# A change to a kernel

A Trainium2 kernel in raw Bass. Each change is traced through the code before it is run; then its result is given, and at the end why.

## The inputs

From the reference program:

~~~python
D_MODEL = 1024
BATCH = 1
SEQ = 2048
DEPTH = 2
GRID_W = 64
CTX_LEN = 256
N_MIXERS = 2
N_A = (DEPTH + 1) // 2
N_B = DEPTH // 2
N_HEADS = 8
NOPE_DIM = 128
ROPE_DIM = 64
V_DIM = 128
Q_LORA = 384
KV_LORA = 256
ATTN_W = N_HEADS * V_DIM
MLA_IN = Q_LORA + KV_LORA + ROPE_DIM + ATTN_W
ROPE_BASE = 10000.0
Q_BLOCK = 128
CONV_W = D_MODEL
CONV_K = 31
CONV_PAD = CONV_K // 2
EPS = 1e-6
kernel_name = "hybrid_mla_conformer_prefix_dit"
_drawn_inputs = setup_inputs
def setup_inputs(seed: int = 0) -> dict:
    key = jax.random.key(seed)
    ks = iter(jax.random.split(key, 32))
    f32 = jnp.float32
    def nrm(shape, scale):
        return jax.random.normal(next(ks), shape, f32) * scale
    d = D_MODEL
    return {
        "x": nrm((BATCH, SEQ, d), 1.0),
        "c": nrm((BATCH, d), 1.0),
        "ctx": nrm((BATCH, CTX_LEN, d), 1.0),
        "c_ctx": nrm((d,), 1.0),
        "w_mod": nrm((DEPTH, d, 3 * d), 0.3 * d ** -0.5),
        "b_mod": nrm((DEPTH, 3 * d), 0.01),
        "g_pre": 1.0 + nrm((DEPTH, d), 0.02),
        "g_post": 1.0 + nrm((DEPTH, d), 0.02),
        "mla_w_in": nrm((N_A, d, MLA_IN), d ** -0.5),
        "mla_g_q": 1.0 + nrm((N_A, Q_LORA), 0.02),
        "mla_w_uq": nrm((N_A, Q_LORA, N_HEADS * (NOPE_DIM + ROPE_DIM)), Q_LORA ** -0.5),
        "mla_g_kv": 1.0 + nrm((N_A, KV_LORA), 0.02),
        "mla_w_ukv": nrm((N_A, KV_LORA, N_HEADS * (NOPE_DIM + V_DIM)), KV_LORA ** -0.5),
        "mla_w_o": nrm((N_A, ATTN_W, d), ATTN_W ** -0.5),
        "cv_w_in": nrm((N_B, d, 3 * CONV_W), d ** -0.5),
        "cv_w_dw": nrm((N_B, CONV_K, 1, CONV_W), CONV_K ** -0.5),
        "cv_b_dw": nrm((N_B, CONV_W), 0.01),
        "cv_g_ln": 1.0 + nrm((N_B, CONV_W), 0.02),
        "cv_b_ln": nrm((N_B, CONV_W), 0.01),
        "cv_w_o": nrm((N_B, CONV_W, d), CONV_W ** -0.5),
    }
def setup_inputs(seed=0):
    import zlib
    import numpy as np
    out = dict(_drawn_inputs(seed))
    spreads = {}
    factors = {'ctx': 5.01,
     'c_ctx': 3.106,
     'b_mod': 3.262,
     'g_pre': 8.0,
     'g_post': 8.0,
     'mla_g_q': 8.0,
     'mla_g_kv': 8.0,
     'cv_b_dw': 46.778,
     'cv_g_ln': 35.909,
     'cv_b_ln': 64.0}
    for name, (base, spread) in spreads.items():
        noise = np.random.default_rng([zlib.crc32(name.encode()), seed]).standard_normal(out[name].shape)
        drawn = base * np.exp(spread * noise) if base else spread * noise
        out[name] = __import__('jax').numpy.asarray(drawn.astype(out[name].dtype))
    for name, factor in factors.items():
        out[name] = (out[name] * factor).astype(out[name].dtype)
    return out
~~~

## The kernel

This version passes the check below. Parts that the changes do not touch are left out, as marked.

~~~python
import itertools
from contextlib import ExitStack
import numpy as np
import concourse.bass as bass
from concourse import mybir
F32 = mybir.dt.float32
F32R = mybir.dt.float32r
ALU = mybir.AluOpType
ACT = mybir.ActivationFunctionType
AXX = mybir.AxisListType.X
P = 128
D = 1024
KD = D // P
SEQ, CTX = 2048, 256
TOK = SEQ + CTX
BLK = 512
NBLK = SEQ // BLK
HEADS, NOPE, ROPE, VDIM = 8, 128, 64, 128
QL, KVL = 384, 256
KQ, KKV = QL // P, KVL // P
CONV_K, PAD = 31, 15
PHASES = 8
CCH = P // PHASES
NCOL = SEQ // PHASES
# ... lines 25 to 28 left out
NKT = TOK // P
# ... lines 30 to 54 left out
def placed(nc, name, shape, dtype, at):
    with ExitStack() as st:
        if at:
            st.enter_context(nc.sbuf_tensor("to_" + name, [P, at // 4], F32))
        return st.enter_context(nc.sbuf_tensor(name, shape, dtype))
# ... lines 60 to 112 left out
def root_mean(nc, net, out, sums, n):
    return nc.scalar.activation(out, sums, ACT.Sqrt, scale=1.0 / n, bias=net.eps[:])
def split3(nc, out, whi, wlo, xhi, xlo, first, last):
    nc.tensor.matmul(out, whi, xhi, start=first, stop=False)
    nc.tensor.matmul(out, whi, xlo, start=False, stop=False)
    return nc.tensor.matmul(out, wlo, xhi, start=False, stop=last)
def scale_rows(nc, net, l, streams):
    scale = 3 * KD * l + KD
# ... lines 121 to 132 left out
def front(nc, net):
    R = BLK // P
# ... lines 135 to 165 left out
    with nc.cleanup_on_exit(), ExitStack() as st:
# ... lines 167 to 170 left out
        whi, wlo = sb("whi", [P, 3, D], F32R), sb("wlo", [P, 3, D], F32R)
        lat = sb("lat", [P, MR * D])
        rs = sb("rs", [P, 2, BLK])
# ... lines 174 to 194 left out
        ps = st.enter_context(nc.psum_tensor("fr_ps", [P, 4, BLK], F32))
        T = st.enter_context(nc.psum_tensor("fr_T", [P, 2, BLK], F32))
# ... lines 197 to 225 left out
        def parts(which):
            return {"kv": (KQ, KKV, BLK), "q": (0, KQ, BLK), "c": (KQ, KKV, CTX)}[which]
# ... lines 228 to 320 left out
        def _(pe):
            def transposes(b, k):
# ... lines 323 to 329 left out
                for r in range(tiles):
                    mm = nc.tensor.transpose(T[:, n % 2, r * P:(r + 1) * P], xt[:, r, k * P:(k + 1) * P], net.ident[:])
# ... lines 332 to 343 left out
            for g, (t, name) in enumerate(seq):
# ... lines 345 to 348 left out
                for o, (kind, i, e, w, ctx) in enumerate(outs[g], first_out[g]):
# ... lines 350 to 354 left out
                    if kind in ("R", "G", "C"):
                        hb = 0 if ctx else hs
                        for k in range(KD):
# ... lines 358 to 365 left out
                            mm = split3(nc, out, whi[:, ws, c], wlo[:, ws, c], hhi[hb][:, k, 0:w], hlo[hb][:, k, 0:w],
                                        k == 0, k == KD - 1)
                    elif kind == "val":
                        n = slice(i * P, (i + 1) * P)
                        for k in range(KKV):
                            c = slice(k * BLK, (k + 1) * BLK)
                            a, b = (chi[:, k, n], clo[:, k, n]) if ctx else (xhi[:, KV0 + k, n], xlo[:, KV0 + k, n])
                            mm = split3(nc, out, a, b, whi[:, ws, c], wlo[:, ws, c], k == 0, k == KKV - 1)
                    else:
                        kc, x0 = (KKV, KV0) if kind == "key" else (KQ, 0)
                        for k in range(kc):
                            c = slice((e * kc + k) * P, (e * kc + k + 1) * P)
                            a, b = (chi[:, k], clo[:, k]) if ctx else (xhi[:, x0 + k], xlo[:, x0 + k])
                            mm = split3(nc, out, whi[:, ws, c], wlo[:, ws, c], a, b, k == 0, k == kc - 1)
# ... lines 380 to 393 left out
        def _(act):
# ... lines 395 to 414 left out
            def modulated(b, k):
# ... lines 416 to 422 left out
                nc.scalar.activation(tmp[:, n % 2, 0:tiles * P], T[:, n % 2, 0:tiles * P], ACT.Identity,
                                     scale=amul[:, 0, k, s:s + 1], bias=mod[:, k, s:s + 1]).then_inc(s_h, 1)
# ... lines 425 to 534 left out
        def normalise(eng, r):
            return eng.tensor_scalar(xt[:, r], xt[:, r], rx[:, r:r + 1], None, ALU.mult)
        @block.vector
        def _(dve):
            def inverse(b):
                dve.wait_ge(s_rt, b + 1)
                r = rx[:, 0:hid[b][2]]
                nc.vector.reciprocal(r, r).then_inc(s_rx, 1)
                if b:
                    dve.wait_ge(s_rx, b + 1)
                    for r in by_vector(b):
                        normalise(nc.vector, r).then_inc(s_xv, 1)
# ... lines 547 to 694 left out
def attention(nc, net):
# ... lines 696 to 701 left out
    with nc.cleanup_on_exit(), ExitStack() as st:
        sb = lambda n, s, d=F32: st.enter_context(nc.sbuf_tensor("at_" + n, s, d))
        prob = sb("prob", [P, 2, QT, TOK])
        vhi, vlo = sb("vhi", [P, NKT, VDIM], F32R), sb("vlo", [P, NKT, VDIM], F32R)
# ... lines 706 to 725 left out
        S = st.enter_context(nc.psum_tensor("at_S", [P, NCHUNK, BLK], F32))
        T = st.enter_context(nc.psum_tensor("at_T", [P, 2, BLK], F32))
# ... lines 728 to 832 left out
        def _(pe):
# ... lines 834 to 852 left out
            def transposes(h, j, n):
# ... lines 854 to 866 left out
                if kt == "den":
                    pe.wait_ge(s_dg, b * QT + QT)
                    nc.tensor.matmul(out, ones[:], dghi[:, j % 2], start=True, stop=False)
                    mm = nc.tensor.matmul(out, ones[:], dglo[:, j % 2], start=False, stop=True)
                else:
                    if kt % (BLK // P) == 0:
                        pe.wait_ge(s_exp, b * (QT * NCHUNK) + ((QT - 1) * NCHUNK + kt // (BLK // P) + 1))
                    for i in range(QT):
                        mm = nc.tensor.transpose(out[:, i * P:(i + 1) * P], prob[:, j % 2, i, kt * P:(kt + 1) * P],
# ... lines 876 to 920 left out
            def step(h, j, n):
# ... lines 922 to 943 left out
        def _(act):
# ... lines 945 to 976 left out
            def high(h, j, n):
                b = index(h, j)
                act.wait_ge(s_tr, h * (SLOTS * NBH) + (n + SLOTS * j + 1))
                kt = slots[n]
                if kt == "den":
                    if not (isinstance(b, int) and b == 0):
                        act.wait_ge(s_gden, b)
                    dst = den[:]
                else:
                    if not (isinstance(b, int) and b == 0 and kt < 3):
                        act.wait_ge(s_mm, b * NKT + (kt - 2))
                    dst = pthi[:, kt % 3]
                nc.scalar.activation(dst, T[:, (n + SLOTS * j) % 2], ACT.Copy).then_inc(s_hi, 1)
                if isinstance(b, int) and b == HEADS * NBH - 1:
                    if n == min(W_HIGH):
                        act.wait_ge(s_tr, b * SLOTS)
                    if n in W_HIGH:
                        w_o0_high(nc, net, act, W_HIGH[n])
                    if n == O_HIGH:
                        heads_high(nc, net, act, 0)
# ... lines 997 to 1048 left out
        def _(dve):
# ... lines 1050 to 1079 left out
            def denominator(h, j, i):
# ... lines 1081 to 1091 left out
                nc.vector.tensor_scalar(dghi[:, j % 2, i * P:(i + 1) * P], net.ident[:], rl[:, i % 2:i % 2 + 1], None,
                                        ALU.mult).then_inc(s_dghi, 1)
            def low(h, j, n):
                kt = slots[n]
                if kt != "den":
                    dve.wait_ge(s_hi, h * (SLOTS * NBH) + (n + SLOTS * j + 1))
                    nc.vector.tensor_tensor(ptlo[:, kt % 3], T[:, (n + SLOTS * j) % 2], pthi[:, kt % 3].bitcast(F32),
                                            ALU.subtract).then_inc(s_lo, 1)
# ... lines 1100 to 1104 left out
            def output(h, j):
# ... lines 1106 to 1110 left out
                nc.vector.tensor_tensor(og[:, j % 2], O[:], gden[:], ALU.mult).then_inc(s_og, 1)
# ... lines 1112 to 1170 left out
            for l in range(2):
                gate = 3 * KD * l + 2 * KD
                nc.vector.tensor_tensor(gp[:, l * KD:(l + 1) * KD], net.mod[:, gate:gate + KD, 0], net.gpost[:, l],
                                        ALU.mult).then_inc(s_gp, 1)
# ... lines 1175 to 1178 left out
        def _(pool):
            def gate(h, j):
# ... lines 1181 to 1185 left out
                nc.gpsimd.tensor_tensor(gden[:], den[:], gst[:, j % 2], ALU.mult).then_inc(s_gden, 1)
# ... lines 1187 to 1196 left out
            def diagonal_low(h, j, i):
# ... lines 1198 to 1201 left out
                nc.gpsimd.tensor_tensor(dgx[:], net.ident[:], rl[:, i % 2:i % 2 + 1].to_broadcast([P, P]),
                                        ALU.mult).then_inc(s_dgx, 1)
                pool.wait_ge(s_dgx, t + 1)
                nc.gpsimd.tensor_tensor(dglo[:, j % 2, i * P:(i + 1) * P], dgx[:],
                                        dghi[:, j % 2, i * P:(i + 1) * P].bitcast(F32), ALU.subtract).then_inc(s_dg, 1)
# ... lines 1207 to 1225 left out
def attn_out(nc, net):
    W = 256
    TB = W // P
    NT = SEQ // P
    R = BLK // P
    W_HIGH, W_LOW = 7, 4
    with nc.cleanup_on_exit(), ExitStack() as st:
        sb = lambda n, s, at: placed(nc, "ao_" + n, s, F32, at)
        whi, wlo, ohi, olo = net.w0hi, net.w0lo, net.o_hi, net.o_lo
# ... lines 1235 to 1240 left out
        ps = st.enter_context(nc.psum_tensor("ao_ps", [P, 3, D], F32))
        T = st.enter_context(nc.psum_tensor("ao_T", [P, 2, BLK], F32))
        s_x, s_st, s_hst = net.sems("ao_x_in", 4), net.sems("ao_stored", 2), net.sems("ao_h_stored", 4)
        s_wlo, s_olo = net.s_w0lo, net.s_olo
        (s_gp, s_y, s_ss, s_rt, s_rs, s_tmp, s_x1, s_sx, s_rtx, s_rx, s_xn, s_T, s_h,
         s_Tl) = (net.sem("ao_" + n) for n in (
             "gp", "y", "ss", "rt", "rs", "tmp", "x1", "sx", "rtx", "rx", "xn", "T", "h",
# ... lines 1248 to 1250 left out
        L = NBLK - 1
        HK = KD // 2
        EARLY = HK + 1
# ... lines 1254 to 1260 left out
        def _(sp):
# ... lines 1262 to 1269 left out
            sp.dma_start(gp[:], net.gp_flat[0:1, :].to_broadcast([P, D])).then_inc(s_gp, 16)
            for n in range(4):
                load_x(n)
            for n in range(NT):
                if n % TB == 0 and n and n // TB + 1 < NT // TB:
                    p = n // TB + 1
                    sp.wait_ge(s_y, n)
                    j = p * W // BLK
# ... lines 1278 to 1282 left out
                for spot in ((n - 1, 1), (n, 0)):
                    t, ks = turned(*spot)
                    for k in ks:
# ... lines 1286 to 1295 left out
        def _(act):
            def stat(n):
                act.wait_ge(s_y, n + 1)
                if n:
                    act.wait_ge(s_sx, n)
                nc.scalar.activation(junk[:], ps[:, n % 3], ACT.Square, accum_out=ss[:, n:n + 1]).then_inc(s_ss, 1)
                act.wait_ge(s_ss, n + 1)
                root_mean(nc, net, rr[:, n:n + 1], ss[:, n:n + 1], D).then_inc(s_rt, 1)
            def stat_x1(n):
# ... lines 1305 to 1308 left out
                root_mean(nc, net, rx[:, n:n + 1], sx[:, n:n + 1], D).then_inc(s_rtx, 1)
            def modulated(t, k):
# ... lines 1311 to 1316 left out
                nc.scalar.activation(to, T[:, n % 2, 0:w], ACT.Identity, scale=amul[:, 1, k, 0:1],
# ... lines 1318 to 1321 left out
            for n in range(NT):
                if n % TB and n // TB and n // TB + 1 < NT // TB:
                    heads_high(nc, net, act, n // TB + 1)
                t, ks = turned(n, 0)
                for k in ks:
                    modulated(t, k)
                stat(n)
                t, ks = turned(n, 1) if n + 1 < NT else (L, range(EARLY))
                for k in ks:
# ... lines 1331 to 1335 left out
            for k in range(HK):
                nc.scalar.activation(hlast[:, k, BLK - P:BLK], ps[:, 1, k * P:(k + 1) * P], ACT.Identity,
                                     scale=amul[:, 1, k, 0:1], bias=mod[:, 3 * KD + k, 0:1])
        @block.vector
        def _(dve):
            def residual(n):
                dve.wait_ge(s_rt, n + 1)
                nc.vector.reciprocal(rr[:, n:n + 1], rr[:, n:n + 1]).then_inc(s_rs, 1)
                dve.wait_ge(s_rs, n + 1)
                nc.vector.scalar_tensor_tensor(out=tmp[:], in0=ps[:, n % 3], scalar=rr[:, n:n + 1], in1=gp[:],
                                               op0=ALU.mult, op1=ALU.mult).then_inc(s_tmp, 1)
# ... lines 1347 to 1351 left out
            def normalise(n):
                dve.wait_ge(s_rtx, n + 1)
                nc.vector.reciprocal(rx[:, n:n + 1], rx[:, n:n + 1]).then_inc(s_rx, 1)
                dve.wait_ge(s_rx, n + 1)
                if n >= 2 * R:
                    dve.wait_ge(s_T, (n // R - 1) * KD)
                nc.vector.tensor_scalar(xn[:, n % (2 * R)], ob[:, n % 2], rx[:, n:n + 1], None, ALU.mult).then_inc(s_xn, 1)
# ... lines 1359 to 1362 left out
            for n in range(NT):
# ... lines 1364 to 1366 left out
                normalise(n)
            dve.wait_ge(s_Tl, 2)
            for k in range(HK, KD):
                nc.vector.tensor_scalar(hlast[:, k, BLK - P:BLK], ps[:, 1, k * P:(k + 1) * P], amul[:, 1, k, 0:1],
                                        mod[:, 3 * KD + k, 0:1], ALU.mult, ALU.add)
        @block.tensor
        def _(pe):
            def transposes(t, k):
# ... lines 1375 to 1378 left out
                for r in range(width(t) // P):
                    mm = nc.tensor.transpose(T[:, n % 2, r * P:(r + 1) * P],
                                             xn[:, t % 2 * R + r, k * P:(k + 1) * P], net.ident[:])
                mm.then_inc(s_T, 1)
            for n in range(NT):
# ... lines 1384 to 1386 left out
                p, tok = n // TB % 2, slice((n % TB) * P, (n % TB + 1) * P)
                for h in range(2):
                    c = slice(h * BLK, (h + 1) * BLK)
                    for k in range(KD):
                        if n == 0 and h == 0:
                            pe.wait_ge(s_wlo, k + 1)
                        mm = split3(nc, ps[:, n % 3, c], ohi[:, p, k, tok], olo[:, p, k, tok],
                                    whi[:, k, c], wlo[:, k, c], k == 0, k == KD - 1)
                    if h == 1:
                        mm.then_inc(s_y, 1)
                    t, ks = turned(n, h)
                    for k in ks:
# ... lines 1399 to 1402 left out
            for half in range(2):
                for k in range(half * HK, (half + 1) * HK):
                    mm = nc.tensor.transpose(ps[:, 1, k * P:(k + 1) * P], xn[:, (NT - 1) % (2 * R), k * P:(k + 1) * P],
                                             net.ident[:])
                mm.then_inc(s_Tl, 1)
def conv_in(nc, net, hhi, hlo, z0, zs, qs):
    GROUPS = D // P
    CH = P // CCH
    with nc.cleanup_on_exit(), ExitStack() as st:
# ... lines 1412 to 1415 left out
        whi, wlo = sb("whi", [P, 3, D], F32R), sb("wlo", [P, 3, D], F32R)
# ... lines 1417 to 1428 left out
        ps = st.enter_context(nc.psum_tensor("ci_ps", [P, 8, BLK], F32))
# ... lines 1430 to 1432 left out
        (s_const, s_pad, s_taps, s_whi, s_wlo, s_ab, s_g, s_sig, s_mul, s_thi, s_tlo, s_uhi, s_ulo, s_bhi, s_blo, s_cv,
         s_z, s_zero, s_z0, s_d, s_zs, s_dsq, s_qs) = (net.sem("ci_" + n) for n in (
             "const", "pad", "taps", "whi", "wlo", "ab", "g", "sig", "mul", "thi", "tlo", "uhi", "ulo", "bhi", "blo",
# ... lines 1436 to 1449 left out
        def banded(t):
            return (t.rearrange("p (j f) -> p j f", j=OFFS).unsqueeze(2).to_broadcast([P, OFFS, CCH, PHASES]),
                    mask[:].unsqueeze(1).unsqueeze(3).to_broadcast([P, OFFS, CCH, PHASES]))
# ... lines 1453 to 1471 left out
        def _(sp):
            for b in range(NBLK - 1):
                for half in range(2):
                    k = slice(half * KD // 2, (half + 1) * KD // 2)
# ... lines 1476 to 1490 left out
            def store_z(g, q):
                sp.wait_ge(s_z, g * CH + (q + 1))
                sp.dma_start(net.z_chunks[bass.ds(g * CH + q, 1)].rearrange("a p n -> p (a n)"),
                             zb[:, q % 2]).then_inc(s_zst[q % 2], 16)
            def body(g, first, last):
# ... lines 1496 to 1498 left out
                for n in range(CH):
# ... lines 1500 to 1503 left out
                    if not last and n < 3:
                        sp.wait_ge(s_wlo, g * 3 + (n + 1))
# ... lines 1506 to 1532 left out
        def w_high(act, g, s, first):
# ... lines 1534 to 1539 left out
            nc.scalar.activation(whi[:, s], wst[:, s], ACT.Copy).then_inc(s_whi, 1)
        @block.scalar
        def _(act):
            def h_high(n):
                if n >= KD:
                    act.wait_ge(s_h[(n - KD) // 4], 16)
                nc.scalar.activation(h_tile(hhi, n), h_tile(raw_h, n), ACT.Copy).then_inc(s_hhi, 1)
# ... lines 1547 to 1556 left out
            def u_high(g, q):
# ... lines 1558 to 1560 left out
                nc.scalar.activation(uhi[:, q % 2, HALO:HALO + NCOL], raw[:, q % 4], ACT.Copy).then_inc(s_uhi, 1)
            def evict_z(g, q):
# ... lines 1563 to 1566 left out
                nc.scalar.activation(zb[:, q % 2], ps[:, 6 + q % 2, 0:NCOL], ACT.Identity,
                                     bias=bdw[:, bass.ds(g * CH + q, 1)]).then_inc(s_z, 1)
# ... lines 1569 to 1573 left out
            def gate(g, b):
                act.wait_ge(s_g, g * 4 + (b + 1))
                sigmoid(g, NBLK + b, ps[:, (8 + b) % 6], False)
            def body(g, first, last):
# ... lines 1578 to 1582 left out
                for n in range(CH):
# ... lines 1584 to 1591 left out
                    if n % 2 == 0:
                        act.wait_ge(s_ab, g * 8 + (n + 1))
                        sigmoid(g, n // 2, ps[:, n % 6], first)
# ... lines 1595 to 1607 left out
                nc.scalar.activation(thi[:], taps[:], ACT.Copy).then_inc(s_thi, 1)
                if not last:
                    for b in range(NBLK):
                        gate(g, b)
                else:
                    gate(g, 0)
                    u_high(g, 0)
                    u_high(g, 1)
                    for x in TAIL[1:]:
# ... lines 1617 to 1620 left out
                        else:
                            gate(g, int(x[1]))
# ... lines 1623 to 1625 left out
        def _(dve):
            def w_low(g, s):
                dve.wait_ge(s_whi, g * 3 + (s + 1))
                nc.vector.tensor_tensor(wlo[:, s], wst[:, s], whi[:, s].bitcast(F32), ALU.subtract).then_inc(s_wlo, 1)
            def product(g, n, dst, src, stored):
# ... lines 1631 to 1633 left out
                nc.vector.tensor_tensor(dst.rearrange("p s n -> p n s"), src.rearrange("p (n s) -> p n s", s=PHASES),
                                        sig[:, n % 2].rearrange("p (n s) -> p n s", s=PHASES),
                                        ALU.mult).then_inc(s_mul, 1)
# ... lines 1637 to 1639 left out
            def chunk_sums(g, q):
                n = g * CH + q
                dve.wait_ge(s_z, n + 1)
# ... lines 1643 to 1649 left out
                nc.vector.tensor_tensor(d[:], zb[:, q % 2], z0[:], ALU.subtract).then_inc(s_d, 1)
                dve.wait_ge(s_d, n + 1)
                nc.vector.tensor_tensor(zs[:], zs[:], d[:], ALU.add).then_inc(s_zs, 1)
            def band_and_low(g, q):
                if not isinstance(g, int) or g or q >= 2:
                    dve.wait_ge(s_cv, g * CH + (q - 1))
                nc.vector.tensor_tensor(bhi[:, q % 2], *banded(thi[:, q].bitcast(F32)), ALU.mult).then_inc(s_bhi, 1)
                dve.wait_ge(s_uhi, g * CH + (q + 1))
                nc.vector.tensor_tensor(ulo[:, q % 2, HALO:HALO + NCOL], raw[:, q % 4],
                                        uhi[:, q % 2, HALO:HALO + NCOL].bitcast(F32), ALU.subtract).then_inc(s_ulo, 1)
            def gate(g, b):
                product(g, NBLK + b, gb[:, b % 2], ps[:, (8 + b) % 6],
                        None if isinstance(g, int) and g == 0 and b < 2 else (s_gst[b % 2], g * 32 + 16 * (b // 2)))
            def h_low(n):
                dve.wait_ge(s_hhi, n + 1)
                nc.vector.tensor_tensor(h_tile(hlo, n), h_tile(raw_h, n), h_tile(hhi, n).bitcast(F32),
                                        ALU.subtract).then_inc(s_hlo, 1)
            def body(g, first, last):
# ... lines 1668 to 1671 left out
                for n in range(CH):
# ... lines 1673 to 1680 left out
                    if n % 2:
                        dve.wait_ge(s_ab, g * 8 + (n + 1))
                        product(g, b, ub[:, b % 2], ps[:, n % 6],
# ... lines 1684 to 1694 left out
                nc.vector.tensor_tensor(tlo[:], taps[:], thi[:].bitcast(F32), ALU.subtract).then_inc(s_tlo, 1)
                if not last:
                    for b in range(NBLK):
                        gate(g, b)
                else:
                    gate(g, 0)
                    band_and_low(g, 0)
                    band_and_low(g, 1)
                    for x in TAIL[1:]:
# ... lines 1704 to 1707 left out
                        else:
                            gate(g, int(x[1]))
# ... lines 1710 to 1722 left out
        def _(pe):
            def product(g, s, bank, b):
                for k in range(KD):
                    if isinstance(g, int) and g == 0 and s == B:
                        pe.wait_ge(s_hlo, (b + 1) % NBLK * KD + k + 1)
                    mm = split3(nc, ps[:, bank], whi[:, s, k * P:(k + 1) * P], wlo[:, s, k * P:(k + 1) * P],
                                hhi[:, home(b), k], hlo[:, home(b), k], k == 0, k == KD - 1)
                return mm
            def convolve(g, q):
# ... lines 1732 to 1734 left out
                if not isinstance(g, int) or g or q >= 2:
                    pe.wait_ge(s_z, g * CH + (q - 1))
                for j in range(OFFS):
                    w = [t[:, q % 2, j].rearrange("p c f -> p (c f)") for t in (bhi, blo)]
                    mm = split3(nc, ps[:, 6 + q % 2, 0:NCOL], w[0], w[1], uhi[:, q % 2, j:j + NCOL],
                                ulo[:, q % 2, j:j + NCOL], j == 0, j == OFFS - 1)
                mm.then_inc(s_cv, 1)
            def gate(g, b):
# ... lines 1743 to 1748 left out
            def body(g, first, last):
                for b in range(NBLK):
                    for s in (B, A):
                        n = 2 * b + s
                        if b == 0:
                            pe.wait_ge(s_wlo, g * 3 + (s + 1))
# ... lines 1755 to 1767 left out
                pe.wait_ge(s_wlo, g * 3 + 3)
                if not last:
                    for b in range(NBLK):
                        gate(g, b)
                else:
                    for x in TAIL:
                        if isinstance(x, int):
                            convolve(g, x)
                        else:
                            gate(g, int(x[1]))
            loop(pe, body)
        @block.gpsimd
        def _(pool):
            def bands(g):
                pool.wait_ge(s_tlo, g + 1)
                for q in range(CH):
                    if not isinstance(g, int) or g or q >= 2:
                        pool.wait_ge(s_cv, g * CH + (q - 1))
                    nc.gpsimd.tensor_tensor(blo[:, q % 2], *banded(tlo[:, q]), ALU.mult).then_inc(s_blo, 1)
# ... lines 1787 to 1790 left out
def conv_out(nc, net, z0, zs, qs):
    W = NCOL
    TB = W // P
    NB = SEQ // W
    HK = KD // 2
    PARTS = P // PHASES
    EACH = D // PARTS
    with nc.cleanup_on_exit(), ExitStack() as st:
        sb = lambda n, s, d=F32: st.enter_context(nc.sbuf_tensor("co_" + n, s, d))
        wlo, whi = (sb(n, [P, KD, D], F32R) for n in ("wlo", "whi"))
        z, gt = sb("z", [P, 2, KD, W]), sb("gt", [P, 2, KD, W])
        vhi, vlo = sb("vhi", [P, 2, KD, W], F32R), sb("vlo", [P, 2, KD, W], F32R)
# ... lines 1803 to 1805 left out
        same, pick = sb("same", [P, CCH, PHASES]), sb("pick", [P, PHASES, P])
        m, m2, dev = sb("m", [P, W]), sb("m2", [P, W]), sb("dev", [P, W])
        mu, rs = sb("mu", [P, 2, W]), sb("rs", [P, 2, W])
        v = sb("v", [P, KD, W])
# ... lines 1810 to 1815 left out
        ps = st.enter_context(nc.psum_tensor("co_ps", [P, 2, D], F32))
        pst = st.enter_context(nc.psum_tensor("co_stat", [P, 2, BLK], F32))
        pall = st.enter_context(nc.psum_tensor("co_all", [P, BLK], F32))
        s_z, s_gt = net.sems("co_z_in", 2), net.sems("co_gt_in", 2)
        s_x, s_st = net.sems("co_x_in", 2), net.sems("co_stored", 2)
        (s_const, s_whi, s_wlo, s_same, s_m, s_all, s_dev, s_m2, s_stat, s_mu, s_rt, s_rs, s_zc, s_zn, s_v, s_vg,
         s_vhi, s_vlo, s_y, s_ss, s_mr, s_rr, s_tmp, s_out) = (net.sem("co_" + n) for n in (
             "const", "whi", "wlo", "same", "m", "all", "dev", "m2", "stat", "mu", "rt", "rs", "zc", "zn", "v",
             "vg", "vhi", "vlo", "y", "ss", "mr", "rr", "tmp", "out"))
        block = st.enter_context(nc.Block())
        def parts(b):
            n = 2 if b == 0 else HK
            return [slice(k, k + n) for k in range(0, KD, n)]
        def before(b):
            return sum(len(parts(x)) for x in range(b))
        def load_zg(sp, b):
            for dst, src, sem in ((z, net.z_phases, s_z), (gt, net.gate1, s_gt)):
                for half in range(2):
                    g = slice(half * HK, (half + 1) * HK)
                    sp.dma_start(dst[:, b % 2, g], src[g, :, b].rearrange("g p n -> p g n")).then_inc(sem[b % 2], 16)
        def rows(dram, b, u):
            return dram.rearrange("(n s) d -> s n d", s=PHASES)[b, u * P:(u + 1) * P, :]
        @block.sync
        def _(sp):
            def load_x(b, u):
                sp.dma_start(xt[:, u], rows(net.x1, b, u)).then_inc(s_x[u], 16)
            load_zg(sp, 0)
            for dst, src in ((gln[:], net.g_ln), (bln[:], net.b_ln), (gp[:], net.gp_flat[1:2, :].to_broadcast([P, D]))):
# ... lines 1844 to 1847 left out
            for b in range(NB):
                if b + 2 < NB:
                    sp.wait_ge(s_vg, before(b + 1))
                    load_zg(sp, b + 2)
                for u in range(TB):
                    sp.wait_ge(s_out, b * TB + (u + 1))
                    sp.dma_start(rows(net.out, b, u), ob[:, u]).then_inc(s_st[u], 16)
                    if b + 1 < NB:
                        load_x(b + 1, u)
            for u in range(TB):
                sp.wait_ge(s_st[u], 16 * NB)
        @block.scalar
        def _(act):
            def mean_and_root(b):
# ... lines 1862 to 1869 stand in the diff
                for i, ks in enumerate(parts(b)):
                    if only not in (None, i):
                        continue
                    act.wait_ge(s_zn, before(b) + (i + 1))
                    for k in range(ks.start, ks.stop):
                        nc.scalar.activation(v[:, k], z[:, b % 2, k], ACT.Silu,
                                             scale=gln[:, k:k + 1], bias=bln[:, k:k + 1]).then_inc(s_v, 1)
            def high(b, only=None):
                if b >= 2:
                    act.wait_ge(s_y, TB * (b - 1))
                for i, k in enumerate(parts(b)):
                    if only not in (None, i):
                        continue
                    act.wait_ge(s_vg, before(b) + (i + 1))
                    nc.scalar.activation(vhi[:, b % 2, k], v[:, k], ACT.Copy).then_inc(s_vhi, 1)
            def stat(b, u):
                n = b * TB + u
                act.wait_ge(s_y, n + 1)
                if n:
                    act.wait_ge(s_ss, n)
                if n >= 2:
                    act.wait_ge(s_tmp, n - 1)
                nc.scalar.activation(junk[:], ps[:, u], ACT.Square, accum_out=ss[:, u:u + 1]).then_inc(s_ss, 1)
                act.wait_ge(s_ss, n + 1)
                root_mean(nc, net, rr[:, u:u + 1], ss[:, u:u + 1], D).then_inc(s_mr, 1)
            def weights_high(first, last):
# ... lines 1896 to 1914 stand in the diff
                if b + 1 < NB:
                    if b:
                        mean_and_root(b + 1)
                    swish(b + 1)
                    high(b + 1)
                stat(b, 0)
            stat(NB - 1, 1)
        @block.vector
        def _(dve):
            def centre(b):
                dve.wait_ge(s_mu, b + 1)
                dve.wait_ge(s_z[b % 2], 32 * (b // 2 + 1))
                for k in parts(b):
# ... lines 1928 to 1936 stand in the diff
                    nc.vector.tensor_tensor(z[:, b % 2, k], z[:, b % 2, k],
                                            rs[:, b % 2].unsqueeze(1).to_broadcast([P, k.stop - k.start, W]),
                                            ALU.mult).then_inc(s_zn, 1)
            def gate(b):
                dve.wait_ge(s_gt[b % 2], 32 * (b // 2 + 1))
                for k in parts(b):
                    dve.wait_ge(s_v, KD * b + k.stop)
                    nc.vector.tensor_tensor(v[:, k], v[:, k], gt[:, b % 2, k], ALU.mult).then_inc(s_vg, 1)
            def low(b):
                for i, k in enumerate(parts(b)):
                    dve.wait_ge(s_vhi, before(b) + (i + 1))
                    nc.vector.tensor_tensor(vlo[:, b % 2, k], v[:, k], vhi[:, b % 2, k].bitcast(F32),
                                            ALU.subtract).then_inc(s_vlo, 1)
            def residual(b, u):
# ... lines 1951 to 1954 left out
                nc.vector.scalar_tensor_tensor(out=tmp[:], in0=ps[:, u], scalar=rr[:, u:u + 1], in1=gp[:],
                                               op0=ALU.mult, op1=ALU.mult).then_inc(s_tmp, 1)
                dve.wait_ge(s_tmp, n + 1)
                dve.wait_ge(s_x[u], 16 * (b + 1))
                if b:
                    dve.wait_ge(s_st[u], 16 * b)
                nc.vector.tensor_tensor(ob[:, u], tmp[:], xt[:, u], ALU.add).then_inc(s_out, 1)
            def weights_low(first, last):
                for k in range(first, last):
# ... lines 1964 to 1981 stand in the diff
            nc.vector.tensor_tensor(dev[:], zs[:], zs[:], ALU.mult).then_inc(s_dev, 1)
            dve.wait_ge(s_dev, 1)
# ... lines 1984 to 1990 stand in the diff
                                           op1=ALU.add).then_inc(s_dev, 1)
            dve.wait_ge(s_dev, 2)
            nc.vector.tensor_tensor(dev[:], dev[:], dev[:], ALU.mult).then_inc(s_dev, 1)
# ... lines 1994 to 2004 stand in the diff
                    normalise(b + 1)
                if b:
                    residual(b - 1, 1)
                if b + 1 < NB:
                    gate(b + 1)
                    low(b + 1)
                residual(b, 0)
            residual(NB - 1, 1)
# ... lines 2013 to 2022 stand in the diff
                             stop=True).then_inc(s_all, 1)
            pe.wait_ge(s_same, 2)
# ... lines 2025 to 2033 stand in the diff
                    for h in range(2):
                        c = slice(h * BLK, (h + 1) * BLK)
                        for k in range(KD):
                            if u == 0 and h == 0:
# ... lines 2038 to 2045 stand in the diff
                            statistics(b + 2)
                    mm.then_inc(s_y, 1)
def build(nc, io, out):
    with ExitStack() as stack:
        net = Net(nc, stack)
        sb = lambda n, s, d=F32: stack.enter_context(nc.sbuf_tensor(n, s, d))
        scratch = lambda n, s: nc.dram_tensor(n, s, F32, kind="Internal").ap()
        net.x, net.ctx, net.c_cols, net.out = io["x"], io["ctx"], io["c_cols"], out
        net.w_mod, net.b_mod, net.g_pre, net.g_post = io["w_mod"], io["b_mod"], io["g_pre"], io["g_post"]
        net.c_rows, net.w_modr, net.w_front, net.g_q, net.g_kv = (
            io[n] for n in ("c_rows", "w_modr", "w_front", "g_q", "g_kv"))
        net.w_o0, net.cv_w_in, net.taps, net.b_dw = io["w_o0"], io["cv_w_in"], io["taps"], io["b_dw"]
        net.g_ln, net.b_ln, net.w_o1 = io["g_ln"], io["b_ln"], io["w_o1"]
        net.ident_in, net.mask_in, net.phase_in, net.rope_tab = (io[n] for n in ("ident", "mask", "phase", "rope_tab"))
        net.gate0 = scratch("silu_gate0", [HEADS, P, SEQ])
        net.qn = scratch("q_nope", [HEADS, P, SEQ])
        net.qr = scratch("q_rope", [HEADS // 2, P, SEQ])
        net.qr_heads = net.qr.rearrange("t (e p) n -> (t e) p n", e=2)
        net.kn = scratch("k_nope", [HEADS, P, TOK])
        net.kr = scratch("k_rope", [P, TOK])
        net.v = scratch("values", [NKT, P, HEADS * VDIM])
        net.og = scratch("attn_gated", [HEADS, P, SEQ])
        net.x1 = scratch("x1", [SEQ, D])
        net.h1 = scratch("h1", [KD, P, SEQ])
        net.u_phases = scratch("u_phases", [KD, P, PHASES, NCOL])
        net.u_chunks = net.u_phases.rearrange("g (q c) s n -> (g q) (c s) n", c=CCH)
        net.z_phases = scratch("z_phases", [KD, P, PHASES, NCOL])
        net.z_chunks = net.z_phases.rearrange("g (q c) s n -> (g q) (c s) n", c=CCH)
        net.gate1 = scratch("silu_gate1", [KD, P, PHASES, NCOL])
        net.gp_row = scratch("gate_rows", [2 * KD, P])
        net.gp_flat = net.gp_row.rearrange("(l k) p -> l (k p)", l=2)
        net.ident, net.ones = sb("ident", [P, P]), sb("ones", [P, P])
        net.eps = sb("eps", [P, 1])
        net.phase = sb("phase", [P, PHASES])
        net.s_wo1 = net.sems("w_o1_in", KD)
        net.s_cw = net.sems("cv_w_in", 3)
        net.s_w0, net.s_o = net.sems("w_o0_in", KD), net.sems("og_in", 2)
        net.s_w0hi, net.s_w0lo, net.s_ohi, net.s_olo = (net.sem(n) for n in ("w_o0_high", "w_o0_low", "og_high", "og_low"))
        net.s_st = net.sems("fr_stored", 4)
        net.s_q = net.sems("q_in", 2)
        net.s_k1, net.s_krin, net.s_krhi, net.s_kr, net.s_khi, net.s_klo, net.s_qhi, net.s_qlo = (net.sem(n) for n in (
            "first_k_in", "kr_in", "kr_high", "kr_low", "k_high", "k_low", "q_high", "q_low"))
        net.s_ogst, net.s_rowst = net.sems("og_stored", 2), net.sem("rows_stored")
        net.mod = sb("mod", [P, 6 * KD, 2])
        net.amul = sb("amul", [P, 2, KD, 2])
        net.cc = sb("c_silu", [P, KD, 2])
        net.bm = sb("b_mod", [P, MOD_TILES])
        net.gpre, net.gpost = sb("g_pre", [P, 2, KD]), sb("g_post", [P, 2, KD])
        held = NBLK * KD * BLK * 4
        net.w0hi, net.w0lo, net.w0raw = (placed(nc, n, [P, KD, D], d, at) for n, d, at in (
            ("w_o0_hi", F32R, 0), ("w_o0_lo", F32R, 92160), ("w_o0_raw", F32, 92160)))
        net.o_hi, net.o_lo, net.o_raw = (placed(nc, n, [P, 2, KD, NCOL], d, at) for n, d, at in (
            ("og_hi", F32R, 129024), ("og_lo", F32R, 145408), ("og_raw", F32, 145408)))
        net.khi, net.klo, net.krhi, net.krlo = (placed(nc, n, [P, TOK], F32R, FIRST_HOME + 4 * TOK * i)
                                                for i, n in enumerate(("at_khi", "at_klo", "at_krhi", "at_krlo")))
        net.mod_raw = placed(nc, "w_mod_raw", [P, KD, D], F32, 0)
        net.k_raw, net.kr_raw = (placed(nc, n, [P, TOK], F32, FIRST_HOME + 4 * TOK * i)
                                 for i, n in ((1, "k_raw"), (3, "kr_raw")))
        net.qst, net.qrst, net.qhi, net.qlo, net.qr_hl = (
            placed(nc, n, [P, 2, BLK], d, FIRST_HOME + 16 * TOK + 8 * BLK * i) for i, (n, d) in enumerate((
                ("at_qst", F32), ("at_qrst", F32), ("at_qhi", F32R), ("at_qlo", F32R), ("at_qr", F32R))))
        net.h1raw = placed(nc, "h1raw", [P, NBLK, KD, BLK], F32, 0)
        net.cw = placed(nc, "cv_w", [P, 3, D], F32, CW_HOME)
        net.w1raw = placed(nc, "w_o1_raw", [P, KD, D], F32, 0)
# ... lines 2110 to 2117 left out
def constants():
# ... lines 2119 to 2125 left out
    for a in range(2):
        for h in range(2):
            rows = slice(a * half + h * half // 2, a * half + (h + 1) * half // 2)
# ... lines 2129 to 2185 left out
~~~

## The check

Each version is built for the chip and then run in the instruction-level simulator with its race detector on. The run must end, and the outputs must be finite and agree with the reference within bounds. A version can fail by a data race, a semaphore race, a deadlock, NaN or inf, wrong values, a read of memory that it has not written, or a refusal by the build. The simulator fills memory that was never written with NaN and refuses most reads of bytes that still belong to an earlier tile.

## Change 1, to the kernel above

~~~diff
--- before.py
+++ after.py
@@ -1862,8 +1862,8 @@
                 act.wait_ge(s_stat, 2 * (b + 1))
                 if b >= 2:
                     act.wait_ge(s_zn, before(b - 1))
-                nc.scalar.activation(mu[:, b % 2], pst[:, 0, 0:W], ACT.Copy, scale=1.0 / PARTS).then_inc(s_mu, 1)
-                root_mean(nc, net, rs[:, b % 2], pst[:, 1, 0:W], D).then_inc(s_rt, 1)
+                nc.scalar.activation(mu[:, b % 2], pst[:, b % 2, 0:W], ACT.Copy, scale=1.0 / PARTS).then_inc(s_mu, 1)
+                root_mean(nc, net, rs[:, b % 2], pst[:, b % 2, W:2 * W], D).then_inc(s_rt, 1)
             def swish(b, only=None):
                 if b:
                     act.wait_ge(s_vlo, before(b))
@@ -1896,19 +1896,24 @@
                 for k in range(first, last):
                     act.wait_ge(net.s_wo1[k], 16)
                     nc.scalar.activation(whi[:, k], wst[:, k], ACT.Copy).then_inc(s_whi, 1)
-            weights_high(0, 5)
+            weights_high(0, 3)
             nc.scalar.activation(warm[:, 0:1], net.eps[:], ACT.Sqrt)
             mean_and_root(0)
+            mean_and_root(1)
             nc.scalar.activation(warm[:, 1:2], net.eps[:], ACT.Silu)
             act.wait_ge(s_const, 48)
-            for i in range(len(parts(0)) + 1):
-                if i < len(parts(0)):
-                    swish(0, i)
-                if i:
-                    high(0, i - 1)
-                    if i < KD - 4:
-                        weights_high(4 + i, 5 + i)
-            mean_and_root(1)
+            swish(0, 0)
+            high(0, 0)
+            swish(0, 1)
+            weights_high(3, 4)
+            high(0, 1)
+            swish(0, 2)
+            weights_high(4, 5)
+            swish(0, 3)
+            high(0, 2)
+            weights_high(5, 6)
+            high(0, 3)
+            weights_high(6, KD)
             for b in range(NB):
                 if b:
                     stat(b - 1, 1)
@@ -1928,9 +1933,11 @@
                     nc.vector.tensor_tensor(z[:, b % 2, k], z[:, b % 2, k],
                                             mu[:, b % 2].unsqueeze(1).to_broadcast([P, k.stop - k.start, W]),
                                             ALU.subtract).then_inc(s_zc, 1)
-            def normalise(b):
+            def inverse(b):
                 dve.wait_ge(s_rt, b + 1)
                 nc.vector.reciprocal(rs[:, b % 2], rs[:, b % 2]).then_inc(s_rs, 1)
+            def normalise(b):
+                inverse(b)
                 dve.wait_ge(s_rs, b + 1)
                 for i, k in enumerate(parts(b)):
                     dve.wait_ge(s_zc, before(b) + (i + 1))
@@ -1964,18 +1971,26 @@
                     dve.wait_ge(s_whi, k + 1)
                     nc.vector.tensor_tensor(wlo[:, k], wst[:, k], whi[:, k].bitcast(F32),
                                             ALU.subtract).then_inc(s_wlo, 1)
-            def gate_and_low_first():
-                dve.wait_ge(s_gt[0], 32)
-                ks = parts(0)
-                for i in range(len(ks) + 1):
-                    if i < len(ks):
-                        dve.wait_ge(s_v, ks[i].stop)
-                        nc.vector.tensor_tensor(v[:, ks[i]], v[:, ks[i]], gt[:, 0, ks[i]], ALU.mult).then_inc(s_vg, 1)
-                        weights_low(3 + i, 4 + i)
-                    if i:
-                        dve.wait_ge(s_vhi, i)
-                        nc.vector.tensor_tensor(vlo[:, 0, ks[i - 1]], v[:, ks[i - 1]], vhi[:, 0, ks[i - 1]].bitcast(F32),
-                                                ALU.subtract).then_inc(s_vlo, 1)
+            def first_part(step, i):
+                ks = parts(0)[i]
+                if step == "centre":
+                    dve.wait_ge(s_mu, 1)
+                    dve.wait_ge(s_z[0], 32)
+                    nc.vector.tensor_tensor(z[:, 0, ks], z[:, 0, ks], mu[:, 0].unsqueeze(1).to_broadcast([P, 2, W]),
+                                            ALU.subtract).then_inc(s_zc, 1)
+                if step == "scale":
+                    dve.wait_ge(s_rs, 1)
+                    dve.wait_ge(s_zc, i + 1)
+                    nc.vector.tensor_tensor(z[:, 0, ks], z[:, 0, ks], rs[:, 0].unsqueeze(1).to_broadcast([P, 2, W]),
+                                            ALU.mult).then_inc(s_zn, 1)
+                if step == "gate":
+                    dve.wait_ge(s_gt[0], 32)
+                    dve.wait_ge(s_v, ks.stop)
+                    nc.vector.tensor_tensor(v[:, ks], v[:, ks], gt[:, 0, ks], ALU.mult).then_inc(s_vg, 1)
+                if step == "low":
+                    dve.wait_ge(s_vhi, i + 1)
+                    nc.vector.tensor_tensor(vlo[:, 0, ks], v[:, ks], vhi[:, 0, ks].bitcast(F32),
+                                            ALU.subtract).then_inc(s_vlo, 1)
             nc.vector.tensor_copy(same[:], phase[:].unsqueeze(1).to_broadcast([P, CCH, PHASES])).then_inc(s_same, 1)
             nc.vector.scalar_tensor_tensor(out=m[:], in0=zs[:], scalar=1.0 / EACH, in1=z0[:], op0=ALU.mult,
                                            op1=ALU.add).then_inc(s_m, 1)
@@ -1984,7 +1999,6 @@
             nc.vector.scalar_tensor_tensor(out=m2[:], in0=dev[:], scalar=-1.0 / EACH, in1=qs[:], op0=ALU.mult,
                                            op1=ALU.add).then_inc(s_m2, 1)
             nc.vector.tensor_copy(pick[:], phase[:].unsqueeze(2).to_broadcast([P, PHASES, P])).then_inc(s_same, 1)
-            weights_low(0, 1)
             dve.wait_ge(s_all, 1)
             dve.wait_ge(s_m2, 1)
             nc.vector.scalar_tensor_tensor(out=dev[:], in0=pall[:, 0:W], scalar=-1.0 / PARTS, in1=m[:], op0=ALU.mult,
@@ -1994,11 +2008,28 @@
             dve.wait_ge(s_dev, 3)
             nc.vector.scalar_tensor_tensor(out=m2[:], in0=dev[:], scalar=float(EACH), in1=m2[:], op0=ALU.mult,
                                            op1=ALU.add).then_inc(s_m2, 1)
-            weights_low(1, 3)
-            centre(0)
-            normalise(0)
-            gate_and_low_first()
-            weights_low(KD - 1, KD)
+            weights_low(0, 2)
+            first_part("centre", 0)
+            inverse(0)
+            first_part("scale", 0)
+            first_part("centre", 1)
+            first_part("scale", 1)
+            first_part("gate", 0)
+            first_part("centre", 2)
+            first_part("scale", 2)
+            first_part("low", 0)
+            first_part("gate", 1)
+            first_part("centre", 3)
+            first_part("scale", 3)
+            first_part("low", 1)
+            weights_low(2, 3)
+            first_part("gate", 2)
+            weights_low(3, 4)
+            first_part("low", 2)
+            first_part("gate", 3)
+            weights_low(4, 5)
+            first_part("low", 3)
+            weights_low(5, KD)
             for b in range(NB):
                 if b + 1 < NB:
                     centre(b + 1)
@@ -2013,10 +2044,10 @@
         @block.tensor
         def _(pe):
             def statistics(b):
-                if b:
-                    pe.wait_ge(s_rt, b)
-                nc.tensor.matmul(pst[:, 0, 0:W], pick[:, b], m[:], start=True, stop=True).then_inc(s_stat, 1)
-                nc.tensor.matmul(pst[:, 1, 0:W], pick[:, b], m2[:], start=True, stop=True).then_inc(s_stat, 1)
+                if b >= 2:
+                    pe.wait_ge(s_rt, b - 1)
+                nc.tensor.matmul(pst[:, b % 2, 0:W], pick[:, b], m[:], start=True, stop=True).then_inc(s_stat, 1)
+                nc.tensor.matmul(pst[:, b % 2, W:2 * W], pick[:, b], m2[:], start=True, stop=True).then_inc(s_stat, 1)
             pe.wait_ge(s_m, 1)
             pe.wait_ge(s_same, 1)
             nc.tensor.matmul(pall[:, 0:W], same[:].rearrange("p c s -> p (c s)"), m[:], start=True,
@@ -2025,9 +2056,25 @@
             pe.wait_ge(s_m2, 2)
             statistics(0)
             statistics(1)
+            for k in range(KD):
+                if k % 2 == 0:
+                    pe.wait_ge(s_vhi, k // 2 + 1)
+                pe.wait_ge(s_wlo, k + 1)
+                for h in range(2):
+                    c = slice(h * BLK, (h + 1) * BLK)
+                    nc.tensor.matmul(ps[:, 0, c], vhi[:, 0, k, 0:P], whi[:, k, c], start=k == 0, stop=False)
+                    nc.tensor.matmul(ps[:, 0, c], vhi[:, 0, k, 0:P], wlo[:, k, c], start=False, stop=False)
+                if k % 2 == 0:
+                    pe.wait_ge(s_vlo, k // 2 + 1)
+                for h in range(2):
+                    c = slice(h * BLK, (h + 1) * BLK)
+                    mm = nc.tensor.matmul(ps[:, 0, c], vlo[:, 0, k, 0:P], whi[:, k, c], start=False, stop=k == KD - 1)
+            mm.then_inc(s_y, 1)
             for b in range(NB):
                 for u in range(TB):
                     n = b * TB + u
+                    if n == 0:
+                        continue
                     if n >= 2:
                         pe.wait_ge(s_tmp, n - 1)
                     tok = slice(u * P, (u + 1) * P)
@@ -2038,8 +2085,6 @@
                                 for i, ks in enumerate(parts(b)):
                                     if ks.start == k:
                                         pe.wait_ge(s_vlo, before(b) + (i + 1))
-                            if n == 0 and h == 0:
-                                pe.wait_ge(s_wlo, k + 1)
                             mm = split3(nc, ps[:, u, c], vhi[:, b % 2, k, tok], vlo[:, b % 2, k, tok],
                                         whi[:, k, c], wlo[:, k, c], k == 0, k == KD - 1)
                         if u == 1 and h == 0 and b + 2 < NB:
~~~

### Trace

1. The hunks in order.
 - ACT `mean_and_root`: reads `pst[:, b % 2, 0:W]` and `pst[:, b % 2, W:2 * W]`, formerly banks 0 and 1 for every b.
 - ACT start: three weight groups first, `mean_and_root(1)` brought forward, then an explicit swish/high/weights order.
 - DVE: `inverse` split out of `normalise`.
 - DVE: `gate_and_low_first` replaced by `first_part` with four steps on `z`, `v`, `vlo`.
 - DVE: `weights_low(0, 1)` removed after the `pick` copy; then an unrolled order for block 0.
 - PE `statistics`: new bank halves, waits `s_rt` at `b - 1`.
 - PE: a separate loop for n = 0 over k, with waits on `s_vhi`, `s_wlo`, `s_vlo`; the main loop skips n = 0 and drops its `s_wlo` wait.

2. Bounds of the new PSUM slices. W = NCOL = 2048/8 = 256, so `W:2 * W` is 256:512 and `pst` is `[P, 2, BLK]` with BLK = 512. Each b keeps both results in one 2 KiB bank. Both matmuls use `start=True`. Does the second destroy the first? The Trainium skill's PSUM page says such a matmul clears bits over the bank, not data, and the first group is already complete with no later accumulation. The mean survives.

3. Does PE write a `pst` bank that ACT reads? `statistics(0)` fills bank 0 and takes `s_stat` to 2; ACT's `mean_and_root(0)` waits for 2. `statistics(1)` meanwhile writes bank 1, which ACT reads only at `s_stat` 4. `statistics(2)` returns to bank 0 and waits `s_rt >= 1`, the root of block 0, issued on ACT after the mean of block 0. ACT is a strict FIFO by the skill's TensorE page, and the root is the last reader. `statistics(3)` waits 2, `statistics(7)` waits 6. Each is the previous user of that bank.

4. Can those waits hang? In the main loop `statistics(b + 2)` runs at u = 1, h = 0 and needs `s_rt >= b + 1`. For b = 0, `mean_and_root(0)` is in the ACT prologue. For b = 5, 6 is needed, from `mean_and_root(5)`, called in ACT's iteration b = 4 after its `stat(3, 1)`. It needs `s_stat >= 12`, supplied by `statistics(5)` in PE's block 3. The order advances.

5. Does the early `mean_and_root(1)` overwrite something? It writes `mu[:, 1]` and `rs[:, 1]`, unused until block 1's `centre` and `normalise`. `mean_and_root(2)` still waits `s_zn >= before(1)` = 4, the last reader of `rs[:, 0]`. The loop's `if b: mean_and_root(b + 1)` begins with 2, so each block is done once. `s_mu` and `s_rt` may stand at 2 while DVE waits for 1. All those increments come from ACT in order, so passing late is harmless.

6. The prologue cross-walk for deadlock, ACT against DVE.
 - ACT raises `s_whi` to 3, then both means. DVE's `weights_low(0, 2)` needs `s_whi` 1 and 2.
 - DVE centre 0, inverse, scale 0 give `s_zn` 1; centre 1 and scale 1 give 2. ACT swish 0 takes `s_v` to 2; `first_part("gate", 0)` waits `ks.stop` = 2 and gives `s_vg` 1; ACT high 0 gives `s_vhi` 1.
 - ACT swish 1 gives `s_v` 4, then weight 3, then waits `s_vg` 2. DVE centre 2 and scale 2 give `s_zn` 3, low 0 has `s_vhi` 1, gate 1 has `s_v` 4. ACT high 1 runs.
 - DVE centre 3 and scale 3 give `s_zn` 4; low 1 needs `s_vhi` 2. ACT swish 2 gives `s_v` 6, weight 4, swish 3 gives 8.
 - DVE weight 2, gate 2 (`s_vg` 3), weight 3 (`s_whi` 4), low 2 (`s_vhi` 3 from high 2), gate 3, weight 4 (`s_whi` 5), low 3 needs `s_vhi` 4, after ACT weight 5, which waits only its DMA semaphore. Then weights 5 to 7 follow ACT's `weights_high(6, KD)`.
 No cycle appears.

7. Same-engine data in `first_part`. Scale reads `z` after `s_zc >= i + 1` and `rs` after `s_rs >= 1`. Low reads `v` that gate wrote; its `s_vhi` wait follows ACT's high, itself behind `s_vg`, so the completion chain covers DVE's own write. Centre waits `s_z[0]` 32, and gate waits `s_gt[0]` 32. Could the later `load_zg(2)` disturb them? It waits `s_vg >= before(1)` = 4, reached only at gate 3, after every such wait and every read of `z[:, 0]`. Totals per block remain 4 for `s_zc`, `s_zn`, `s_vg`, `s_vlo`, so block 1's counts hold.

8. Removed `weights_low(0, 1)`: its successor still has `dve.wait_ge(s_all, 1)` and `dve.wait_ge(s_m2, 1)`, and the later `dev` operations keep `s_dev` 2 and 3. It carried no other data. The weight order 0,1 | 2 | 3 | 4 | 5..7 remains ascending on both engines, so `s_wlo >= k + 1` names group k.

9. The weight buffers could alias: `net.w1raw` is placed at 0, and `wlo` is the first tensor of conv_out. The line binding `wst` is left out. Even in place, DVE writes `wlo[:, k]` only after `s_whi >= k + 1`, when ACT has read `wst[:, k]`, and the operation is elementwise at one address.

10. PE's new loop. `ps[:, 0, c]` for h = 0, 1 is two separate 2 KiB banks, so `start=k == 0` once per bank does not clear the other group. Each k gives vhi·whi, vhi·wlo, vlo·whi, the same three terms as `split3`. At k = 0 the waits are `s_vhi` 1, `s_wlo` 1, `s_vlo` 1; at k = 3, `s_wlo` 4 with part 1 already awaited at k = 2; at k = 7, `s_wlo` 8 and part 3 awaited at k = 6. `whi` is covered because `s_wlo` follows `s_whi`. The operands keep F32R types, and `0:P` equals the old token slice for u = 0.

11. The rest of PE. The final `mm.then_inc(s_y, 1)` follows the last h = 1 matmul and gives 1; n = 1 gives 2. `continue` at n = 0 skips only u = 0 work, while `statistics(b + 2)` is under u = 1. n = 1 reads block 0's `vlo` after `s_vlo` 4 and all weights after `s_wlo` 8, already awaited on PE. No prologue step on ACT or DVE needs `s_y`, so n = 0 cannot be waited for too early. `ps`, `pst` and `pall` occupy 4 + 2 + 1 banks, so the interleaving does not share a bank.

12. Weighing: no fault has followed from the printed lines. The riskiest new access is `statistics(b)` rewriting bank `b % 2` with the weaker wait; `pe.wait_ge(s_rt, b - 1)` closes it, since that is the root reading the same bank two blocks earlier. The interleaved n = 0 accumulation is closed by its per-part waits and separate banks. The forecast is a pass.

Verdict before the run: it passes the check (chance of passing: 90 in 100).

### Result

The version passed the check. It also gave the right result on a Trainium2 chip.

## Why change 1 passed

A near version failed with a data race:

~~~text
PsumBankConflict: PSUM bank conflict (core 0): Activation READ(co_stat) and the earlier PE WRITE(co_stat) both use PSUM bank 4, partitions 0-31, and nothing orders them: the earlier instruction is PE instruction #13950 and engine Activation is only synchronized with PE instructions through #13949.
Prior Instruction I-20184 :  PE Matmult out=[dt.float32@co_stat_set+256:[[1024, 128], [1, 256]]] in=[dt.float32@co_m_set:[[256, 128], [1, 256]], dt.float32@co_pick_set+128:[[1024, 128], [1, 128]]] start_tensor_calc=True stop_tensor_calc=True tile_size=(128, 128) tile_position=(0, 0)  update:S[co_stat]++1
[cut]
~~~

From that version to this one:

~~~diff
--- before.py
+++ after.py
@@ -1829,6 +1829,4 @@
         def before(b):
             return sum(len(parts(x)) for x in range(b))
-        def stat_cols(b):
-            return slice(b % 2 * W, (b % 2 + 1) * W)
         def load_zg(sp, b):
             for dst, src, sem in ((z, net.z_phases, s_z), (gt, net.gate1, s_gt)):
@@ -1865,6 +1863,6 @@
                 if b >= 2:
                     act.wait_ge(s_zn, before(b - 1))
-                nc.scalar.activation(mu[:, b % 2], pst[:, 0, stat_cols(b)], ACT.Copy, scale=1.0 / PARTS).then_inc(s_mu, 1)
-                root_mean(nc, net, rs[:, b % 2], pst[:, 1, stat_cols(b)], D).then_inc(s_rt, 1)
+                nc.scalar.activation(mu[:, b % 2], pst[:, b % 2, 0:W], ACT.Copy, scale=1.0 / PARTS).then_inc(s_mu, 1)
+                root_mean(nc, net, rs[:, b % 2], pst[:, b % 2, W:2 * W], D).then_inc(s_rt, 1)
             def swish(b, only=None):
                 if b:
@@ -2049,6 +2047,6 @@
                 if b >= 2:
                     pe.wait_ge(s_rt, b - 1)
-                nc.tensor.matmul(pst[:, 0, stat_cols(b)], pick[:, b], m[:], start=True, stop=True).then_inc(s_stat, 1)
-                nc.tensor.matmul(pst[:, 1, stat_cols(b)], pick[:, b], m2[:], start=True, stop=True).then_inc(s_stat, 1)
+                nc.tensor.matmul(pst[:, b % 2, 0:W], pick[:, b], m[:], start=True, stop=True).then_inc(s_stat, 1)
+                nc.tensor.matmul(pst[:, b % 2, W:2 * W], pick[:, b], m2[:], start=True, stop=True).then_inc(s_stat, 1)
             pe.wait_ge(s_m, 1)
             pe.wait_ge(s_same, 1)
~~~

The place most easily broken is the mean and square statistics in `pst`. Before the change every b used banks 0 and 1, and `if b:` with `pe.wait_ge(s_rt, b)` held PE until ACT had read the previous result. The change weakens that to `pe.wait_ge(s_rt, b - 1)` for b >= 2, so `statistics(1)` runs with nothing ordering it against ACT's reads for b = 0.

That is safe because `pst[:, b % 2, 0:W]` and `pst[:, b % 2, W:2 * W]` give each b a whole bank. ACT's wait for `2 * (b + 1)` covers both of its matmuls. Bank 0 returns only at `statistics(2)`, behind `s_rt` 1.

The near version put the parity in the columns with `stat_cols`, so means of both parities shared bank 0 of `co_stat`. This is bank 4, as `co_ps` fills four banks. Its message names a PE write at `co_stat_set+256`, that is `statistics(1)`, against an ACT read of the same bank, partitions 0-31; ACT was synchronised only through #13949, one instruction earlier. The columns were disjoint, but the rule, in the message and in the Trainium skill's PSUM page, goes by bank and quadrant.

The trace in hindsight. The forecast was right. Step 3 decided it: PE writes bank 1 while ACT reads bank 0, and the return to bank 0 waits for the root. Step 7 is false at "Totals per block remain 4": `parts(b)` gives 4 parts only for b = 0 and 2 for each later block, so the counts continue as 4, 6, 8; its `before(1)` = 4 is right. Step 6 is inexact at "weights 5 to 7 follow ACT's `weights_high(6, KD)`": weight 5 needs only `s_whi` 6, from `weights_high(5, 6)`, and its finding of no cycle stands. Step 9 rested on the left-out binding of `wst`. The pass settles the doubt about the merged order of `first_part`, the weight groups and the n = 0 loop, in the simulator and in one chip result.

To carry over. When a wait is loosened so that PE may run one result ahead of its reader, check that the two results lie in different PSUM banks, since disjoint columns of one bank still conflict.
